# A change to a kernel

A Trainium2 kernel in raw Bass. Each change is traced through the code before it is run; then its result is given, and at the end why.

## The inputs

From the reference program:

~~~python
D_MODEL = 1024
BATCH = 1
SEQ = 1024
DEPTH = 2
N_MIXERS = 2
RMS_EPS = 1e-6
SB_HEADS = 8
SB_HEAD_DIM = D_MODEL // SB_HEADS
SB_WIDTH = SB_HEADS * SB_HEAD_DIM
Q_BLOCK = 128
HG_HEAD_K = 128
HG_HEADS = D_MODEL // HG_HEAD_K
HG_HEAD_V = D_MODEL // HG_HEADS
HG_KEY_WIDTH = HG_HEADS * HG_HEAD_K
HG_VALUE_WIDTH = HG_HEADS * HG_HEAD_V
CHUNK = 64
kernel_name = "hybrid_stickbreaking_hgrn2_trunk"
_drawn_inputs = setup_inputs
def setup_inputs(seed: int = 0) -> dict:
    key = jax.random.key(seed)
    ks = jax.random.split(key, 12)
    n_a = (DEPTH + 1) // 2
    n_b = DEPTH // 2
    def normal(k, shape, scale):
        return jax.random.normal(k, shape, jnp.float32) * scale
    return {
        "x": normal(ks[0], (BATCH, SEQ, D_MODEL), 1.0),
        "sb_norm": 1.0 + normal(ks[1], (n_a, D_MODEL), 0.02),
        "sb_w_in": normal(ks[2], (n_a, D_MODEL, 4 * SB_WIDTH), D_MODEL ** -0.5),
        "sb_q_gain": 1.0 + normal(ks[3], (n_a, SB_HEAD_DIM), 0.02),
        "sb_k_gain": 1.0 + normal(ks[4], (n_a, SB_HEAD_DIM), 0.02),
        "sb_w_out": normal(ks[5], (n_a, SB_WIDTH, D_MODEL), SB_WIDTH ** -0.5),
        "hg_norm": 1.0 + normal(ks[6], (n_b, D_MODEL), 0.02),
        "hg_w_in": normal(ks[7], (n_b, D_MODEL, 2 * HG_KEY_WIDTH + 2 * HG_VALUE_WIDTH), D_MODEL ** -0.5),
        "hg_o_gain": 1.0 + normal(ks[8], (n_b, HG_HEAD_V), 0.02),
        "hg_w_out": normal(ks[9], (n_b, HG_VALUE_WIDTH, D_MODEL), HG_VALUE_WIDTH ** -0.5),
        "hg_lb_logits": normal(ks[10], (DEPTH, HG_KEY_WIDTH), 0.1),
    }
def setup_inputs(seed=0):
    import zlib
    import numpy as np
    out = dict(_drawn_inputs(seed))
    spreads = {}
    factors = {'sb_norm': 4.118,
     'sb_q_gain': 8.0,
     'sb_k_gain': 8.0,
     'hg_norm': 3.879,
     'hg_o_gain': 5.51,
     'hg_lb_logits': 8.0}
    for name, (base, spread) in spreads.items():
        noise = np.random.default_rng([zlib.crc32(name.encode()), seed]).standard_normal(out[name].shape)
        drawn = base * np.exp(spread * noise) if base else spread * noise
        out[name] = __import__('jax').numpy.asarray(drawn.astype(out[name].dtype))
    for name, factor in factors.items():
        out[name] = (out[name] * factor).astype(out[name].dtype)
    return out
~~~

## The kernel

This version passes the check below. Parts that the changes do not touch are left out, as marked.

~~~python
from contextlib import ExitStack
import concourse.bass as bass
from concourse import mybir
ALU = mybir.AluOpType
ACT = mybir.ActivationFunctionType
AX = mybir.AxisListType
F32 = mybir.dt.float32
F32R = mybir.dt.float32r
I32 = mybir.dt.int32
P = 128
D_MODEL = 1024
SEQ = 1024
KT = D_MODEL // P
TILES = SEQ // P
HEADS = D_MODEL // P
# ... lines 16 to 23 left out
def build_trunk(nc, x, sb_norm, sb_w_in, sb_q_gain, sb_k_gain, sb_w_out,
# ... lines 25 to 27 left out
    mixed = nc.dram_tensor("mixed_scratch", (2, HEADS, P, SEQ), F32).ap()
    h1 = nc.dram_tensor("h1_scratch", (SEQ, D_MODEL), F32).ap()
    w_out_hi = nc.dram_tensor("w_out_hi_scratch", (2, D_MODEL, D_MODEL), F32).ap()
    w_out_lo = nc.dram_tensor("w_out_lo_scratch", (2, D_MODEL, D_MODEL), F32).ap()
    with ExitStack() as ctx:
        def sb(name, shape, dt=F32, into=ctx):
            return into.enter_context(nc.sbuf_tensor(name, shape, dt))
        consts = {
            "ident": sb("ident", [P, P]),
# ... lines 37 to 70 left out
        p_pair = [ctx.enter_context(nc.psum_tensor(f"p_pair{i}", [P, 4, P], F32)) for i in range(2)]
# ... lines 72 to 74 left out
        with ExitStack() as first_layer:
            ut_hi = sb("ut_hi", [P, KT, SEQ], F32R, first_layer)
            ut_lo = sb("ut_lo", [P, KT, SEQ], F32R, first_layer)
# ... lines 78 to 87 left out
            next_hi = ctx.enter_context(nc.sbuf_tensor("next_hi", [P, KT, SEQ], F32R, side="right"))
            next_lo = ctx.enter_context(nc.sbuf_tensor("next_lo", [P, KT, SEQ], F32R, side="right"))
# ... lines 90 to 120 left out
        last = act.activation(hi, source, ACT.Copy)
# ... lines 122 to 125 left out
        last = dve.tensor_tensor(lo, source, hi.bitcast(F32), ALU.subtract)
# ... lines 127 to 139 left out
def load_first_residuals(sp, stage, residual, link):
    for i in range(2):
        sp.dma_start(flat(stage[2 + i]), residual[i * P:(i + 1) * P, :]).then_inc(link["r_loaded"][i], 16)
def multiply_row(pe, banks, parts, tile, w_hi, w_lo, link, h):
    pe.wait_ge(link["m_ready"], tile + 1 if h < EARLY else 3)
    pe.wait_ge(link["row_loaded"][h], 32)
    for half in range(2):
        cols = slice(half * HALF, (half + 1) * HALF)
        matmul_exact(pe, banks[half][:, :, :].rearrange("p a b -> p (a b)"), parts["hi"][tile][:, h, :],
# ... lines 149 to 153 left out
    return bass.AP(tensor=whole.tensor, offset=whole.offset,
                   ap=[whole.ap[0], [HALF + half, 2], [2 * half, HALF // (2 * half)], [1, half]])
def rights(t, half):
    whole = t[:, :]
    return bass.AP(tensor=whole.tensor, offset=whole.offset + half,
                   ap=[whole.ap[0], [HALF - half, 2], [2 * half, HALF // (2 * half)], [1, half]])
def left_ends(t, half):
    whole = t[:, :]
    return bass.AP(tensor=whole.tensor, offset=whole.offset + half - 1,
                   ap=[whole.ap[0], [HALF + 1, 2], [2 * half, HALF // (2 * half)], [0, half]])
def right_ends(t, half):
    whole = t[:, :]
    return bass.AP(tensor=whole.tensor, offset=whole.offset + 2 * half - 1,
                   ap=[whole.ap[0], [HALF - (2 * half - 1), 2], [2 * half, HALF // (2 * half)], [0, half]])
def shared_lefts(t, half):
    whole = t[:, :]
    return bass.AP(tensor=whole.tensor, offset=whole.offset,
                   ap=[whole.ap[0], [half, 2], [2 * half, HALF // (2 * half)], [1, half]])
# ... lines 172 to 181 left out
def flat(t):
    return t[:, :, :].rearrange("p a b -> p (a b)")
def load_raw_half(sp, m_in, w_out, link, group, j):
# ... lines 185 to 188 left out
    sp.dma_start(flat(m_in[0])[:, cols], rows).then_inc(link["w_raw_loaded"][i], 16)
def split_half_hi(act, m_in, link, group, j):
    i, cols = split_rows(j)
    act.wait_ge(link["w_raw_loaded"][i], (group * 2 + j // 2) * 16 + 16)
    act.activation(flat(m_in[1])[:, cols].bitcast(F32R), flat(m_in[0])[:, cols],
                   ACT.Copy).then_inc(link["w_hi_made"], 1)
def split_half_lo(dve, m_in, link, group, j):
    _, cols = split_rows(j)
    dve.wait_ge(link["w_hi_made"], group * 4 + j + 1)
    dve.tensor_tensor(flat(m_in[0])[:, cols].bitcast(F32R), flat(m_in[0])[:, cols], flat(m_in[1])[:, cols],
                      ALU.subtract).then_inc(link["w_lo_made"], 1)
def store_half(sp, m_in, w_out, link, group, j):
    i, cols = split_rows(j)
    sp.wait_ge(link["w_lo_made"], group * 4 + j + 1)
    for part in range(2):
        sp.dma_start(w_out[1 + part][bass.ds((group * 2 + j // 2) * P, P), cols],
                     flat(m_in[1 - part])[:, cols]).then_inc(link["w_parts_stored"][i], 16)
# ... lines 206 to 222 left out
def build_attention(nc, c, small_inputs, x, gain, stage, m_in, link, w_in, w_out, ut_hi, ut_lo,
# ... lines 224 to 266 left out
    with ExitStack() as ctx:
        def sb(name, shape, dt=F32):
            return ctx.enter_context(nc.sbuf_tensor("a_" + name, shape, dt))
# ... lines 270 to 274 left out
        squares = [sb(f"squares{i}", [P, P]) for i in range(2)]
# ... lines 276 to 279 left out
        qt_hi = [sb(f"qt_hi{b}", [P, SEQ], F32R) for b in range(2)]
        qt_lo = [sb(f"qt_lo{b}", [P, SEQ], F32R) for b in range(2)]
        kt_hi = [sb(f"kt_hi{b}", [P, SEQ], F32R) for b in range(2)]
        kt_lo = [sb(f"kt_lo{b}", [P, SEQ], F32R) for b in range(2)]
        v_hi = [sb(f"v_hi{b}", [P, TILES, P], F32R) for b in range(2)]
        v_lo = [sb(f"v_lo{b}", [P, TILES, P], F32R) for b in range(2)]
        gated = [sb(f"gated{b}", [P, SEQ]) for b in range(2)]
        beta = [sb(f"beta{i}", [P, SEQ]) for i in range(2)]
        skip = [sb(f"skip{i}", [P, SEQ + 1]) for i in range(2)]
        wt_hi = sb("wt_hi", [P, TILES, 2, P], F32R)
        wt_lo = sb("wt_lo", [P, TILES, 2, P], F32R)
        diagonal = sb("diagonal", [P, SEQ + 1])
# ... lines 292 to 299 left out
        p_z = [flat(bank) for bank in p_pair] + [psum("p_z2", [P, HALF])[:, :]]
# ... lines 301 to 346 left out
        def turn_events(plan, projects, first_head):
            events = []
            for i in range(USES):
                for when in ("before", "after"):
                    if when == "after" and projects and i >= 3 and i % 2 == 1:
                        events.append(("qk", (i - 3) // 2))
# ... lines 353 to 378 left out
        def known_first(h):
            return isinstance(h, int) and h <= 0
# ... lines 381 to 451 left out
        def _(act):
# ... lines 453 to 465 left out
            def square_x(i):
# ... lines 467 to 471 left out
                act.activation(x_squares, x_tile[i % 2][:, :], ACT.Square,
# ... lines 473 to 530 left out
            def step(h, b, plan, projects):
                n, nb = h + 1, 1 - b
                for i in range(USES):
# ... lines 534 to 541 left out
                    if projects and i >= 3 and i % 2 == 1:
# ... lines 543 to 548 left out
                        bank = turn_bank(plan, ("qk", m))
# ... lines 550 to 589 left out
        def _(dve):
# ... lines 591 to 605 left out
            def norm_x(i):
# ... lines 607 to 612 left out
                dve.scalar_tensor_tensor(out=normed[i % 2][:, 0:D_MODEL], in0=x_tile[i % 2][:, :],
                                         scalar=x_inv_rms[i % 2][:, 0:1], in1=gain_rows,
                                         op0=ALU.mult, op1=ALU.mult).then_inc(normed_ready, 1)
# ... lines 616 to 622 left out
            def weigh(h, i):
# ... lines 624 to 628 left out
                dve.tensor_tensor_scan(chain, chain, diagonal[:, SEQ - width:SEQ + 1][:, ::-1], 0.0, ALU.mult,
                                       ALU.add).then_inc(scan_done, 1)
                dve.wait_ge(scan_done, TILES * h + i + 1)
                dve.tensor_tensor(beta[i % 2][:, 0:width], beta[i % 2][:, 0:width],
                                  skip[i % 2][:, 1:width + 1], ALU.mult).then_inc(weights_ready, 1)
# ... lines 634 to 662 left out
            def gate_outputs(h, b, g):
# ... lines 664 to 666 left out
                dve.tensor_tensor(gated[b][:, cols], gated[b][:, cols],
                                  p_o[:, :, :].rearrange("p a b -> p (a b)"),
                                  ALU.mult).then_inc(o_gated, 1)
            def finish_gate(n, nb, i, t):
                cols = slice(t * HALF, (t + 1) * HALF)
                dve.wait_ge(gate_sigmoid, GATE * n + t + 1)
                dve.tensor_tensor(gated[nb][:, cols], gated[nb][:, cols], p_wide[i % 2],
                                  ALU.mult).then_inc(gate_ready, 1)
            def step(h, b, plan, projects):
                n, nb = h + 1, 1 - b
                for i in range(USES):
# ... lines 678 to 681 left out
                    if known_first(n) and i == 1:
                        dve.wait_ge(qk_gains_loaded, 16 * 2)
                        dve.scalar_tensor_tensor(out=c["qk_gain"][:, :], in0=c["q_gain"][:, :],
                                                 scalar=float(P) ** 0.5, in1=c["k_gain"][:, :],
                                                 op0=ALU.mult, op1=ALU.mult).then_inc(dve_made, 1)
                    if known_first(n) and i == NAT:
                        dve.wait_ge(small_loaded, 16 * 3)
                        dve.tensor_scalar(c["o_scale"][:, :], c["o_gain"][:, :], float(P) ** 0.5, None,
                                          ALU.mult)
# ... lines 691 to 693 left out
                    if projects and i >= 3 and i % 2 == 1:
# ... lines 695 to 698 left out
                        bank = turn_bank(plan, ("qk", m))
# ... lines 700 to 702 left out
                        dve.scalar_tensor_tensor(out=kt_lo[nb][:, cols],
                                                 in0=bank[:, 2:4, :].rearrange("p a b -> p (a b)"),
                                                 scalar=c["qk_gain"][:, 0:1], in1=kt_hi[nb][:, cols].bitcast(F32),
                                                 op0=ALU.mult, op1=ALU.subtract).then_inc(qk_ready, 1)
                    kind, t = projection(plan, i)
                    if projects and kind == "qkv":
# ... lines 709 to 713 left out
                        for part in range(2):
                            dve.tensor_tensor_reduce(squares[part][:, :], raw[t % 4][:, part, :],
                                                     raw[t % 4][:, part, :], 1.0, 0.0, ALU.mult, ALU.add,
# ... lines 717 to 744 left out
        def _(pool):
            def rms_of_x(i):
                pool.wait_ge(x_sum_ready, i + 1)
                pool.tensor_scalar(x_mean_sq[i % 2][:, :], x_sum_sq[i % 2][:, :], 1.0 / D_MODEL, RMS_EPS,
                                   ALU.mult, ALU.add).then_inc(x_mean_ready, 1)
# ... lines 750 to 755 left out
            pool.memset(c["ident"][:, :], 0.0).then_inc(pool_made, 1)
            pool.wait_ge(pool_made, 2)
            pool.affine_select(out=c["ident"][:, :], in_=c["ident"][:, :], compare_op=ALU.not_equal, fill=1.0,
# ... lines 759 to 762 left out
            for i in range(2):
                pool.memset(skip[i][:, SEQ:SEQ + 1], 1.0).then_inc(pool_made, 1)
            pool.memset(diagonal[:, :], 0.0).then_inc(pool_made, 1)
            rms_of_x(1)
            def step(h, b, plan, projects):
# ... lines 768 to 770 left out
                for i in range(NAT):
                    if known_first(n) and i + 2 < TILES:
                        rms_of_x(i + 2)
                    if known_first(n) and i == NAT - 1:
                        pool.wait_ge(pool_made, 7)
                        pool.tensor_copy(diagonal[:, SEQ - P:SEQ], c["ident"][:, :]).then_inc(pool_made, 1)
# ... lines 777 to 780 left out
                    pool.tensor_tensor(mean_sq[i % 2][:, :], sum_sq[i % 2][:, :], c["head_eps"][:, 0:2],
                                       ALU.add).then_inc(mean_ready, 1)
# ... lines 783 to 788 left out
                    pool.tensor_tensor(rms[:, 2:3], rms[:, 0:1], c["minus_one"][:, :], ALU.mult).then_inc(rms_ready, 1)
# ... lines 790 to 792 left out
                    pool.tensor_tensor(k_scaled[i % 4][:, :], raw[i % 4][:, 1, :], rms[:, 1:2].to_broadcast([P, P]),
                                       ALU.mult).then_inc(k_ready, 1)
            heads(pool, step)
        @block.tensor
        def _(pe):
# ... lines 798 to 813 left out
            def keep_running(count):
                for _ in range(count):
                    pe.transpose(p_o[:, 0, :], c["ident"][:, :], c["ident"][:, :])
            def turn_x(i):
                pe.wait_ge(normed_ready, i + 1)
                for half in range(2):
# ... lines 820 to 822 left out
                    for q in range(4):
                        kt = 4 * half + q
                        last = pe.transpose(p_z[use % 3][:, q * P:(q + 1) * P], normed[i % 2][:, kt * P:(kt + 1) * P],
                                            c["ident"][:, :])
                    last.then_inc(x_turned, 1)
            def turn_qk(h, m, plan):
                n = h + 1
                pe.wait_ge(k_ready, 2 * (NAT * n + 2 * m + 2))
                bank_is_read(h, plan, ("qk", m))
                bank = turn_bank(plan, ("qk", m))
                for t in range(2):
                    pe.transpose(bank[:, t, :], raw[(2 * m + t) % 4][:, 0, :], c["ident"][:, :])
                    last = pe.transpose(bank[:, 2 + t, :], k_scaled[(2 * m + t) % 4][:, :], c["ident"][:, :])
# ... lines 836 to 854 left out
            def turn_weights(h, plan, d, j):
                pe.wait_ge(weights_ready, TILES * of_head(h, 0, d)[0] + j + 1)
                for u in range(Z_UNITS[j]):
# ... lines 858 to 860 left out
                    for s in range(blocks.start, blocks.stop):
                        last = pe.transpose(turn_bank(plan, event)[:, s - blocks.start, :],
                                            beta[j % 2][:, s * P:(s + 1) * P], c["ident"][:, :])
# ... lines 864 to 948 left out
def build_output_projection(nc, tag, c, stage, m_in, link, mixed, w_hi, w_lo, residual, dst,
# ... lines 950 to 955 left out
    with ExitStack() as ctx:
        def sb(name, shape, dt=F32):
            return ctx.enter_context(nc.sbuf_tensor(f"{tag}_{name}", shape, dt))
# ... lines 959 to 961 left out
        h_tile = [flat(stage[2 + i]) if i < 2 else h_rows[i % 2][:, :] for i in range(TILES)]
        p_y = [flat(bank) for bank in p_proj + p_pair]
        if gain is not None:
            gain_rows = sb("gain_rows", [P, D_MODEL])
            normed = [sb(f"normed{i}", [P, D_MODEL]) for i in range(2)]
            squares = normed
# ... lines 968 to 1023 left out
        def _(act):
# ... lines 1025 to 1029 left out
            for i in range(TILES + 1):
                if gain is None and i + 3 < TILES:
                    mixed_hi(i + 3)
                if gain is not None and i < TILES:
# ... lines 1034 to 1039 left out
                    act.activation(squares[i % 2][:, :], h_tile[i], ACT.Square,
# ... lines 1041 to 1054 left out
        def _(dve):
# ... lines 1056 to 1061 left out
            def add_residual(i):
                dve.wait_ge(r_loaded[i % 2], 16 * (i // 2 + 1))
                for half in range(2):
                    cols = slice(half * HALF, (half + 1) * HALF)
                    dve.wait_ge(y_done, 2 * i + half + 1)
                    dve.tensor_tensor(h_tile[i][:, cols], h_tile[i][:, cols],
                                      p_y[(2 * i + half) % 4], ALU.add).then_inc(h_ready, 1)
            add_residual(0)
            for i in range(TILES + 1):
# ... lines 1071 to 1081 left out
                if gain is not None and i < TILES:
# ... lines 1083 to 1088 left out
                    dve.scalar_tensor_tensor(out=normed[i % 2][:, :], in0=h_tile[i],
                                             scalar=inv_rms[i % 2][:, 0:1], in1=gain_rows[:, :],
                                             op0=ALU.mult, op1=ALU.mult).then_inc(normed_ready, 1)
# ... lines 1092 to 1102 left out
        def _(pool):
            if gain is None:
                return
            for i in range(TILES):
                pool.wait_ge(sum_ready, i + 1)
                pool.tensor_scalar(mean_sq[i % 2][:, :], sum_sq[i % 2][:, :], 1.0 / D_MODEL, RMS_EPS,
                                   ALU.mult, ALU.add).then_inc(mean_ready, 1)
# ... lines 1110 to 1115 left out
        def _(pe):
# ... lines 1117 to 1124 left out
            def turn_tile(j):
                pe.wait_ge(normed_ready, j + 1)
                for half in range(2):
                    if j >= 1:
                        pe.wait_ge(lo_ready, 2 * (j - 1) + half + 1)
                    for q in range(4):
                        kt = 4 * half + q
                        last = pe.transpose(turned[half][:, q, :], normed[j % 2][:, kt * P:(kt + 1) * P],
                                            c["ident"][:, :])
# ... lines 1134 to 1152 left out
                pe.wait_ge(m_ready, split_count(i))
                for half in range(2):
                    pe.wait_ge(h_ready, 2 * i + half - 3)
                    product(i, half, range(HEADS)).then_inc(y_done, 1)
                    if gain is not None and half == 0:
                        turn_tile(i - 2)
            if gain is not None:
                turn_tile(TILES - 2)
                project_first_half(0, KT - 2)
                turn_tile(TILES - 1)
                project_first_half(0, KT)
                project_first_half(1, KT)
def build_hgrn(nc, c, stage, m_in, link, w, w_in, w_out, ut_hi, ut_lo,
               w_qf_hi, w_qf_lo, w_ig_hi, w_ig_lo, parts, p_proj, p_pair, mixed, residual):
    L = len(LEVELS)
    MASKED = L - 1
# ... lines 1169 to 1174 stand in the diff
        def psum(name, shape):
            return ctx.enter_context(nc.psum_tensor("g_" + name, shape, F32))
        def sem(name):
            return ctx.enter_context(nc.semaphore("g_" + name))
        q = [sb(f"q{b}", [P, SEQ]) for b in range(2)]
        k = [sb(f"k{b}", [P, SEQ]) for b in range(2)]
        prefix = [sb(f"prefix{b}", [P, SEQ]) for b in range(2)]
        suffix = sb("suffix", [P, SEQ])
        value = [sb(f"value{b}", [P, TILES, P]) for b in range(2)]
        gate = [sb(f"gate{b}", [P, TILES, P]) for b in range(2)]
        q_right = [sb(f"q_right{i}", [P, HALVES]) for i in range(2)]
        k_left = [sb(f"k_left{i}", [P, HALVES]) for i in range(2)]
        score_rows = [sb(f"scores{b}", [P, SEQ]) for b in range(2)]
        level_mask = sb("level_mask", [P, MASKED, HALF])
        scores = [rows[:, :].rearrange("p (m t) -> p m t", m=TILES) for rows in score_rows]
        q_chunk = sb("q_chunk", [P, SEQ])
# ... lines 1191 to 1196 stand in the diff
        squares = [sb(f"squares{i}", [P, P]) for i in range(2)]
        sum_sq = sb("sum_sq", [P, TILES])
        sum_eps = sb("sum_eps", [P, TILES])
        inv_rms = sb("inv_rms", [P, TILES])
        out_turned = sb("out_turned", [P, SEQ])
        waits_taken = sb("waits_taken", [P, 1])
        p_wide = [bank[:, :, :].rearrange("p a b -> p (a b)") for bank in p_proj]
        p_level = [psum(f"p_level{i}", [P, HALF]) for i in range(2)]
        p_misc = [psum(f"p_misc{i}", [P, 4, P]) for i in range(2)] + p_pair
        p_last = [bank[:, :].rearrange("p (a b) -> p a b", b=P) for bank in p_level]
        w_loaded, w_hi_ready, w_ready = w["w_loaded"], w["w_hi_ready"], w["w_ready"]
        proj_done = w["proj_done"]
        q_sigmoid = sem("q_sigmoid")
        q_ready = sem("q_ready")
        f_sigmoid = sem("f_sigmoid")
        fk_ready = sem("fk_ready")
        ig_copied = sem("ig_copied")
        gate_ready = sem("gate_ready")
        masks_made = sem("masks_made")
        masks_spread = sem("masks_spread")
# ... lines 1217 to 1222 left out
        chunk_ready = sem("chunk_ready")
# ... lines 1224 to 1234 left out
        o_turned = sem("o_turned")
        out_ready = sem("out_ready")
# ... lines 1237 to 1245 left out
            step(HEADS - 1, 1, True, False)
        def tile_masks(first, count):
            whole = level_mask[:, :, :].rearrange("p n (e c) -> p (n e) c", e=2)
            return whole[:, :, first * P // 2:(first + count) * P // 2]
        def level_bank(level):
            return p_level[level % 2]
        def wide(n, i):
            if known_first(n) and i < 4:
                return p_wide[i // 2] if i % 2 == 0 else flat(p_pair[i // 2])
            return p_wide[i % 2]
        def projected(n, i):
            if known_first(n) and i < 4:
                return [1, 3, 2, 4][i]
            return USES * n + i + 1
        def known_first(h):
# ... lines 1261 to 1266 stand in the diff
            def load_out(r):
                if r < KT - 1:
                    sp.wait_ge(link["rows_free"], r + 1)
                else:
                    sp.wait_ge(proj_done, USES * HEADS)
                load_w_out(sp, ut_hi, ut_lo, w_out, link, r)
            def load(h, p):
                if not known_first(h):
                    sp.wait_ge(w_ready[p], h)
                load_columns(sp, stage, w_in, h, p).then_inc(w_loaded[p], 16)
            def store(h):
                sp.wait_ge(out_ready, 2 * h + 2)
                sp.dma_start(mixed[bass.ds(h, 1), :, :].rearrange("o p s -> p (o s)"),
                             out_turned[:, :]).then_inc(out_stored, 16)
            for h in range(1, 3):
# ... lines 1282 to 1305 left out
        def _(act):
# ... lines 1307 to 1325 left out
            def copy_keys(h):
                for u in range(2):
                    act.wait_ge(k_turned_done, 2 * h + u + 1)
                    if not known_first(h):
                        act.wait_ge(update_done, 2 * h)
                    act.activation(k_turned[:, 4 * u:4 * u + 4 - u, :], p_misc[u][:, 0:4 - u, :],
                                   ACT.Copy).then_inc(k_turned_ready, 1)
            def copy_values_and_gates(b, i):
                both = p_wide[i % 2][:, :].rearrange("p (t a v) -> p t a v", t=2, a=2)
                tiles = slice(2 * (i - 4), 2 * (i - 4) + 2)
                act.activation(value[b][:, tiles, :], both[:, :, 0, :], ACT.Copy)
                act.activation(gate[b][:, tiles, :], both[:, :, 1, :], ACT.Sigmoid).then_inc(ig_copied, 1)
            def square_outputs(h):
                for m in range(TILES):
                    act.wait_ge(o_ready, TILES * h + m + 1)
                    if m >= 2 or not known_first(h):
                        act.wait_ge(sums_ready, TILES * h + m - 1)
                    if m == 0 and not known_first(h):
                        act.wait_ge(rms_ready, 2 * h - 1)
                    act.activation(squares[m % 2][:, :], o[:, m, :], ACT.Square,
                                   accum_out=sum_sq[:, m:m + 1]).then_inc(sums_ready, 1)
            def last_head_hi(u):
                act.wait_ge(o_turned, 2 * (HEADS - 1) + u + 1)
                act.activation(parts["last_hi"][:, 4 * u:4 * u + 4, :], in_tile_order(p_last[u], 4 * u), ACT.Copy,
                               scale=c["o_scale"][:, 0:1]).then_inc(link["last_hi_ready"], 1)
            def finish(h, b):
                copy_keys(h)
                place_last(h, b)
                split_mixed_hi(act, m_in, parts, link, 2)
                square_outputs(h)
                split_mixed_hi(act, m_in, parts, link, 3)
                for u in range(2):
                    last_head_hi(u)
            def step(h, b, mixes, projects):
                if not projects:
                    finish(h, b)
                    return
                n, nb = h + 1, 1 - b
                early = isinstance(n, int) and n < 2
                last_head = isinstance(n, int) and n == HEADS - 1
                for i in range(USES):
# ... lines 1367 to 1373 left out
                    if mixes and projects and i == 3:
                        place_last(h, b)
                    if mixes and i == 4:
                        copy_keys(h)
                    if mixes and i == 6:
# ... lines 1379 to 1384 left out
                    elif projects:
                        act.wait_ge(proj_done, projected(n, i))
                        cols = slice((i % 2) * HALF, (i % 2 + 1) * HALF)
                        if i == 0 and not early:
                            act.wait_ge(state_ready, (TILES - 1) * (n - 1))
                            act.wait_ge(o_gated, n - 1)
                            act.wait_ge(chunk_ready, n - 1)
# ... lines 1392 to 1401 left out
                    if mixes and i == 7:
                        for u in range(2):
                            act.wait_ge(o_turned, 2 * h + u + 1)
                            if u == 0 and not known_first(h):
                                act.wait_ge(out_stored, 16 * h)
                            act.activation(out_turned[:, u * HALF:(u + 1) * HALF].rearrange("p (a b) -> p a b", b=P),
                                           in_tile_order(p_misc[2 + u], 4 * u), ACT.Copy,
                                           scale=c["o_scale"][:, 0:1]).then_inc(out_ready, 1)
# ... lines 1410 to 1413 left out
        def _(dve):
# ... lines 1415 to 1421 left out
            def prepare(h, b, level):
                half = LEVELS[level]
                pre, suf = prefix[b], suffix
                if level == 0:
# ... lines 1426 to 1429 left out
                    else:
                        dve.wait_ge(chunk_ready, h)
# ... lines 1432 to 1442 left out
                else:
                    dve.tensor_tensor(k_out, k_in, lefts(suf, half), ALU.mult).then_inc(prepared, 1)
                    dve.wait_ge(doubled, 2 * (L * h + level))
                dve.tensor_tensor(q_out, rights(q[b], half), rights(pre, half),
                                  ALU.mult).then_inc(prepared, 1)
# ... lines 1448 to 1451 left out
                else:
                    dve.tensor_tensor(lefts(suf, half), lefts(suf, half), right_ends(pre, half),
                                      ALU.mult).then_inc(doubled, 1)
                dve.wait_ge(prepared, 2 * (L * h + level) + 2)
                dve.wait_ge(doubled, 2 * (L * h + level) + 1)
                dve.tensor_tensor(rights(pre, half), rights(pre, half), left_ends(pre, half),
                                  ALU.mult).then_inc(doubled, 1)
            def place(h, b, level):
                half = LEVELS[level]
                bank = level_bank(level)
                dve.wait_ge(level_done, L * h + level + 1)
                if level == 0 and not (isinstance(h, int) and h < 2):
                    dve.wait_ge(o_done, 2 * (h - 1))
                if level >= 1:
                    dve.wait_ge(level_placed, MASKED * h + level)
                dve.memset(waits_taken[:, :], 0.0)
                dve.wait_ge(masks_spread, 2)
                mask = level_mask[:, level, :].bitcast(I32).rearrange("p (e b r) -> p e b r", e=2, r=half)
                dve.copy_predicated(rights(score_rows[b], half), mask,
                                    bank[:, :].rearrange("p (e b r) -> p e b r", e=2, r=half)
                                    ).then_inc(level_placed, 1)
            def chunk_keys(h, b):
                dve.wait_ge(doubled, 2 * L * (h + 1))
# ... lines 1475 to 1481 stand in the diff
                dve.tensor_tensor(q_chunk[:, :], q[b][:, :], prefix[b][:, :], ALU.mult).then_inc(chunk_ready, 1)
            def states(h, b, banks):
                for m in range(TILES - 1):
                    bank = banks[m // 4][:, m % 4, :]
                    dve.wait_ge(update_done, 2 * h + m // 4 + 1)
                    if m == 0:
                        if not known_first(h):
                            dve.wait_ge(o_done, 2 * h)
                        dve.tensor_copy(state[:, 1, :], bank).then_inc(state_ready, 1)
                    else:
                        dve.wait_ge(state_ready, (TILES - 1) * h + m)
                        dve.scalar_tensor_tensor(out=state[:, m + 1, :], in0=state[:, m, :],
# ... lines 1494 to 1502 stand in the diff
                                             in1=p_misc[m // 4][:, m % 4, :], op0=ALU.mult,
                                             op1=ALU.add).then_inc(o_ready, 1)
            def finish_gates(h, b, i):
                dve.wait_ge(ig_copied, 4 * h + i - 3)
                tiles = slice(2 * (i - 4), 2 * (i - 4) + 2)
                both = p_wide[i % 2][:, :].rearrange("p (t a v) -> p t a v", t=2, a=2)
                dve.tensor_tensor(gate[b][:, tiles, :], gate[b][:, tiles, :], both[:, :, 1, :],
                                  ALU.mult).then_inc(gate_ready, 1)
            def gate_outputs(h, b):
                dve.wait_ge(rms_ready, 2 * h + 2)
                dve.wait_ge(gate_ready, 4 * h + 4)
                for m in range(TILES):
# ... lines 1515 to 1527 stand in the diff
                                         in0=in_tile_order(p_last[u], 4 * u), scalar=c["o_scale"][:, 0:1],
                                         in1=parts["last_hi"][:, 4 * u:4 * u + 4, :].bitcast(F32),
                                         op0=ALU.mult, op1=ALU.subtract).then_inc(link["last_ready"], 1)
            def finish(h, b):
                prepare(h, b, 5)
                prepare(h, b, 6)
                chunk_keys(h, b)
# ... lines 1535 to 1543 stand in the diff
                for u in range(2):
                    last_head_lo(u)
            def step(h, b, mixes, projects):
                if not projects:
                    finish(h, b)
                    return
                n, nb = h + 1, 1 - b
                last_head = isinstance(n, int) and n == HEADS - 1
                for i in range(USES):
                    if mixes and projects and i < 3:
                        prepare(h, b, 4 + i)
                        place(h, b, 3 + i)
# ... lines 1556 to 1563 stand in the diff
                        if i == 7:
                            place(n, nb, 2)
                        prepare(n, nb, {4: 0, 5: 1, 6: 3, 7: 4}[i])
                    if last_head and i in (4, 5):
# ... lines 1568 to 1573 stand in the diff
                        outputs(h, b)
                    if projects and not last_head and i >= 5:
                        place(n, nb, i - 5)
                    if last_head and i >= 5:
                        place(n, nb, {5: 0, 6: 1, 7: 3}[i])
                    if mixes and i == 7:
                        gate_outputs(h, b)
                    if projects and i in (1, 2):
                        split_lo(n, i + 1)
                    if projects and i in (4, 5) and not last_head:
                        split_lo(n + 1, i - 4)
                    if projects:
                        cols = slice((i % 2) * HALF, (i % 2 + 1) * HALF)
                        if i < 2:
                            dve.wait_ge(q_sigmoid, 2 * n + i + 1)
                            dve.tensor_tensor(q[nb][:, cols], q[nb][:, cols], wide(n, i),
                                              ALU.mult).then_inc(q_ready, 1)
                        elif i < 4:
                            dve.wait_ge(f_sigmoid, 2 * n + i - 1)
                            scale = c["one_minus_lower"][:, bass.ds(n, 1)]
                            dve.tensor_scalar(prefix[nb][:, cols], prefix[nb][:, cols], scale,
                                              c["lower"][:, bass.ds(n, 1)], ALU.mult, ALU.add)
                            dve.tensor_scalar(k[nb][:, cols], k[nb][:, cols], scale, None,
                                              ALU.mult).then_inc(fk_ready, 1)
                        elif not last_head or i < 6:
                            finish_gates(n, nb, i)
                        elif i == 7:
                            for use in (6, 7):
# ... lines 1602 to 1607 stand in the diff
            pool.memset(tile_masks(0, 1), 1.0).then_inc(masks_made, 1)
            pool.wait_ge(masks_made, 1)
            for n, half in enumerate(LEVELS[:MASKED]):
                for e in range(2):
                    mask = level_mask[:, n, e * HALF // 2:e * HALF // 2 + P // 2]
                    mask = mask.rearrange("p (b r) -> p b r", r=half)
                    pool.affine_select(out=mask, in_=mask, compare_op=ALU.is_ge, fill=0.0, base=-e * half,
                                       pattern=[[-2 * half, P // 2 // half], [0, half]],
                                       channel_multiplier=1).then_inc(masks_made, 1)
                    pool.wait_ge(masks_made, 2 + 2 * (2 * n + e))
                    pool.affine_select(out=mask, in_=mask, compare_op=ALU.is_gt, fill=0.0, base=half + e * half,
                                       pattern=[[2 * half, P // 2 // half], [0, half]],
                                       channel_multiplier=-1).then_inc(masks_made, 1)
            for i in range(2):
                pool.memset(score_rows[i][:, :], 0.0).then_inc(masks_made, 1)
            def step(h, b, mixes, projects):
                if not mixes:
# ... lines 1625 to 1628 left out
                pool.tensor_tensor(sum_eps[:, :], sum_sq[:, :], c["head_eps"][:, :], ALU.add).then_inc(rms_ready, 1)
# ... lines 1630 to 1635 left out
        def _(pe):
# ... lines 1637 to 1641 left out
                    pe.wait_ge(last_placed, h)
                elif level == 1 and not known_first(h):
                    pe.wait_ge(level_placed, MASKED * h)
                bank = level_bank(level)[:, :].rearrange("p (e m t) -> p e m t", e=2, m=TILES // 2)
                right = q_right[level % 2][:, :].rearrange("p (e m t) -> p e m t", e=2, m=TILES // 2)
                for m in range(TILES // 2):
                    last = pe.matmul(bank[:, :, m, :], k_left[level % 2][:, m * P:(m + 1) * P], right[:, :, m, :],
                                     start=True, stop=True)
                last.then_inc(level_done, 1)
            def turn_keys(h):
                pe.wait_ge(k_chunk_ready, h + 1)
                if not known_first(h):
                    pe.wait_ge(o_ready, TILES * h)
                for u in range(2):
                    for m in range(4 - u):
                        last = pe.transpose(p_misc[u][:, m, :],
# ... lines 1658 to 1670 stand in the diff
                    for m in range(4 * u, min(4 * u + 4, TILES - 1)):
                        last = pe.matmul(banks[u][:, m % 4, :], k_turned[:, m, :], value[b][:, m, :],
                                         start=True, stop=True)
# ... lines 1674 to 1679 stand in the diff
                        last = pe.matmul(dst, scores[b][:, m, :], value[b][:, m, :], start=True,
                                         stop=(m == 0))
                        if m > 0:
                            pe.wait_ge(state_ready, (TILES - 1) * h + m)
                            last = pe.matmul(dst, q_chunk[:, m * P:(m + 1) * P], state[:, m, :],
                                             start=False, stop=True)
                    last.then_inc(o_done, 1)
            def turn_outputs(h, banks):
                pe.wait_ge(o_gated, h + 1)
                for u in range(2):
                    pe.wait_ge(state_ready, (TILES - 1) * (h + 1))
                    for m in range(4):
                        last = pe.transpose(banks[u][:, m, :], o[:, 4 * u + m, :], c["ident"][:, :])
                    last.then_inc(o_turned, 1)
            def last_tiles(i):
                def partial(tile, kt):
# ... lines 1696 to 1715 left out
                    partial(6, kt)
                    last = partial(7, kt)
                    last.then_inc(link["rows_free"] if kt < KT - 1 else proj_done, 1)
            def rows(tiles, r):
                for tile in tiles:
                    multiply_row(pe, (p_proj, p_pair)[tile], parts, tile, ut_hi, ut_lo, link, r)
            def finish(h, b):
                pe.wait_ge(gate_ready, 4 * HEADS)
                rows((0,), 0)
                pe.wait_ge(out_ready, 2 * h)
                rows((1,), 0)
                multiply_level(h, 5)
                rows((0, 1), 1)
                turn_keys(h)
                multiply_level(h, 6)
                rows((0,), 2)
# ... lines 1732 to 1742 stand in the diff
                turn_outputs(h, p_last)
                rows((0, 1), 6)
            def step(h, b, mixes, projects):
                if not projects:
                    finish(h, b)
                    return
                n, nb = h + 1, 1 - b
                last_head = isinstance(n, int) and n == HEADS - 1
                for i in range(USES):
                    if projects:
                        if i in (0, 1) and not known_first(n):
                            pe.wait_ge(gate_ready, 4 * (n - 1) + 3 + i)
                        if i in (2, 3) and not known_first(n):
                            pe.wait_ge(q_ready, 2 * n + i - 1)
                        if i == 4 and known_first(n):
# ... lines 1758 to 1776 left out
                                last = matmul_exact(pe, wide(n, i), w_qf_hi[:, kt, i // 2, :],
                                                    w_qf_lo[:, kt, i // 2, :], ut_hi[:, kt, cols],
                                                    ut_lo[:, kt, cols], kt == 0, kt == KT - 1)
                        else:
                            for t in range(2):
                                tile = 2 * (i - 4) + t
                                rows = slice(tile * P, (tile + 1) * P)
                                for kt in range(KT):
                                    last = matmul_exact(pe, p_wide[i % 2][:, t * 2 * P:(t + 1) * 2 * P],
                                                        ut_hi[:, kt, rows], ut_lo[:, kt, rows],
                                                        w_ig_hi[:, kt, :, :].rearrange("p a b -> p (a b)"),
                                                        w_ig_lo[:, kt, :, :].rearrange("p a b -> p (a b)"),
                                                        kt == 0, kt == KT - 1)
                        if not (last_head and i >= 6):
                            last.then_inc(proj_done, 1)
                    if mixes and projects and i < 3:
# ... lines 1793 to 1809 stand in the diff
                        turn_outputs(h, p_misc[2:4])
            for h in range(-1, HEADS):
                step(h, h % 2, h >= 0, h < HEADS - 1)
_INS = ["x", "sb_norm", "sb_w_in", "sb_q_gain", "sb_k_gain", "sb_w_out",
        "hg_norm", "hg_w_in", "hg_o_gain", "hg_w_out", "hg_lb_logits"]
def kernel(**inputs):
    import numpy as _np
    import concourse.bacc as _bacc
    from concourse import mybir as _mybir
    from concourse.bass_utils import run_bass_kernel_spmd as _run
    nc = _bacc.Bacc("TRN2", target_bir_lowering=False, num_devices=1, dynamic_dma_scratch_size=1024)
    arrays, args = {}, []
    for name in _INS:
        a = _np.ascontiguousarray(inputs[name])
        arrays[f"in_{name}_dram"] = a
        args.append(nc.dram_tensor(f"in_{name}_dram", a.shape, _mybir.dt.from_np(a.dtype), kind="ExternalInput").ap())
# ... lines 1826 to 1829 left out
~~~

## The check

Each version is built for the chip and then run in the instruction-level simulator with its race detector on. The run must end, and the outputs must be finite and agree with the reference within bounds. A version can fail by a data race, a semaphore race, a deadlock, NaN or inf, wrong values, a read of memory that it has not written, or a refusal by the build. The simulator fills memory that was never written with NaN and refuses most reads of bytes that still belong to an earlier tile.

## Change 1, to the kernel above

~~~diff
--- before.py
+++ after.py
@@ -1169,6 +1169,8 @@
     SPLIT_AT = [3, 4, 6, 7]
     HALVES = SEQ // 2
     USES = 8
+    BLOCK = 32
+    PARTIALS = SEQ // BLOCK
     with ExitStack() as ctx:
         def sb(name, shape, dt=F32):
             return ctx.enter_context(nc.sbuf_tensor("g_" + name, shape, dt))
@@ -1191,6 +1193,8 @@
         k_chunk = sb("k_chunk", [P, SEQ])
         qk = sb("qk", [P, SEQ])
         self_score = sb("self_score", [P, TILES])
+        same_row = sb("same_row", [P, BLOCK])
+        same_block = sb("same_block", [P, P // BLOCK])
         k_turned = sb("k_turned", [P, TILES, P])
         state = sb("state", [P, TILES, P])
         o = sb("o", [P, TILES, P])
@@ -1261,6 +1265,8 @@
             return isinstance(h, int) and h <= 0
         def splits_rows(h):
             return not isinstance(h, int)
+        def self_steps(h, steps):
+            return 4 * h + steps + 2
         block = ctx.enter_context(nc.Block())
         @block.sync
         def _(sp):
@@ -1475,7 +1481,7 @@
                 if not known_first(h):
                     dve.wait_ge(o_done, 2 * h)
                     dve.wait_ge(k_turned_done, 2 * h)
-                    dve.wait_ge(self_done, 2 * h)
+                    dve.wait_ge(self_done, h)
                 dve.tensor_tensor(k_chunk[:, :], k[b][:, :], suffix[:, :], ALU.mult).then_inc(k_chunk_ready, 1)
             def chunk_queries(h, b):
                 dve.tensor_tensor(qk[:, :], q[b][:, :], k[b][:, :], ALU.mult)
@@ -1494,9 +1500,7 @@
                                                  scalar=prefix[b][:, tile_end(m):tile_end(m) + 1], in1=bank,
                                                  op0=ALU.mult, op1=ALU.add).then_inc(state_ready, 1)
             def outputs(h, b):
-                dve.wait_ge(self_ready, 2 * h + 2)
-                if not known_first(h):
-                    dve.wait_ge(o_turned, 2 * h)
+                dve.wait_ge(self_ready, self_steps(h, 4))
                 for m in range(TILES):
                     dve.wait_ge(o_done, 2 * h + m // 4 + 1)
                     dve.scalar_tensor_tensor(out=o[:, m, :], in0=value[b][:, m, :], scalar=self_score[:, m:m + 1],
@@ -1515,13 +1519,24 @@
                     ins = dve.scalar_tensor_tensor(out=o[:, m, :], in0=o[:, m, :], scalar=inv_rms[:, m:m + 1],
                                                    in1=gate[b][:, m, :], op0=ALU.mult, op1=ALU.mult)
                 ins.then_inc(o_gated, 1)
-            def sum_self_scores(h, banks):
+            def fold_self_products(h):
+                dve.wait_ge(chunk_ready, h + 1)
+                if not known_first(h):
+                    dve.wait_ge(o_turned, 2 * h)
+                dve.transpose(flat(o), qk[:, :]).then_inc(self_ready, 1)
+                dve.wait_ge(self_ready, self_steps(h, 1))
+                dve.tensor_reduce(qk[:, :PARTIALS], flat(o).rearrange("p (n i) -> p n i", i=BLOCK), AX.X,
+                                  ALU.add).then_inc(self_ready, 1)
+            def pick_self_scores(h, banks):
+                picked = qk[:, PARTIALS:2 * PARTIALS].rearrange("p (m n) -> p m n", m=TILES)
+                sums = banks[1][:, 3, :PARTIALS].rearrange("p (m n) -> p m n", m=TILES)
+                dve.wait_ge(self_done, h + 1)
+                dve.tensor_tensor(picked, sums, same_block[:, :].unsqueeze(1).broadcast_to([P, TILES, P // BLOCK]),
+                                  ALU.mult).then_inc(self_ready, 1)
+                dve.wait_ge(self_ready, self_steps(h, 3))
                 if not known_first(h):
                     dve.wait_ge(o_ready, TILES * h)
-                for u in range(2):
-                    dve.wait_ge(self_done, 2 * h + u + 1)
-                    dve.tensor_reduce(self_score[:, 4 * u:4 * u + 4], banks[u][:, :, :], AX.X,
-                                      ALU.add).then_inc(self_ready, 1)
+                dve.tensor_reduce(self_score[:, :], picked, AX.X, ALU.add).then_inc(self_ready, 1)
             def last_head_lo(u):
                 dve.wait_ge(link["last_hi_ready"], u + 1)
                 dve.scalar_tensor_tensor(out=parts["last_lo"][:, 4 * u:4 * u + 4, :],
@@ -1535,9 +1550,10 @@
                 place(h, b, 4)
                 place(h, b, 5)
                 chunk_queries(h, b)
-                sum_self_scores(h, p_misc)
                 states(h, b, p_last)
+                fold_self_products(h)
                 split_mixed_lo(dve, m_in, parts, link, 2)
+                pick_self_scores(h, p_last)
                 outputs(h, b)
                 gate_outputs(h, b)
                 split_mixed_lo(dve, m_in, parts, link, 3)
@@ -1556,8 +1572,7 @@
                     if mixes and projects and i == 3:
                         chunk_keys(h, b)
                         chunk_queries(h, b)
-                    if mixes and i == 4:
-                        sum_self_scores(h, p_misc[2:4])
+                        fold_self_products(h)
                     if projects and not last_head and i >= 4:
                         prepare(n, nb, i - 4)
                     if last_head and i >= 4:
@@ -1568,6 +1583,7 @@
                         split_mixed_lo(dve, m_in, parts, link, i - 4)
                     if mixes and i == 5:
                         states(h, b, p_misc[2:4])
+                        pick_self_scores(h, p_misc[2:4])
                     if last_head and i == 5:
                         prepare(n, nb, 2)
                     if mixes and i == 6:
@@ -1602,6 +1618,10 @@
                                 finish_gates(n, nb, use)
                     if splits_rows(h) and i in SPLIT_AT:
                         split_half_lo(dve, m_in, link, h - 1, SPLIT_AT.index(i))
+            by_block = c["ident"][:, :].rearrange("p (n j) -> p n j", j=BLOCK)
+            dve.tensor_reduce(same_row[:, :], by_block.rearrange("p n j -> p j n"), AX.X,
+                              ALU.add).then_inc(self_ready, 1)
+            dve.tensor_reduce(same_block[:, :], by_block, AX.X, ALU.add).then_inc(self_ready, 1)
             heads(dve, step)
         @block.gpsimd
         def _(pool):
@@ -1658,13 +1678,11 @@
                                             k_chunk[:, (4 * u + m) * P:(4 * u + m + 1) * P],
                                             c["ident"][:, :])
                     last.then_inc(k_turned_done, 1)
-            def turn_self_products(h, banks):
-                pe.wait_ge(chunk_ready, h + 1)
-                for u in range(2):
-                    for m in range(4):
-                        last = pe.transpose(banks[u][:, m, :], qk[:, (4 * u + m) * P:(4 * u + m + 1) * P],
-                                            c["ident"][:, :])
-                    last.then_inc(self_done, 1)
+            def sum_self_products(h, banks):
+                pe.wait_ge(self_ready, self_steps(h, 2))
+                pe.matmul(banks[1][:, 3, :PARTIALS],
+                          same_row[:, :].unsqueeze(1).broadcast_to([P, P // BLOCK, BLOCK]),
+                          qk[:, :PARTIALS], start=True, stop=True).then_inc(self_done, 1)
             def update(h, b, banks):
                 for u in range(2):
                     pe.wait_ge(k_turned_ready, 2 * h + u + 1)
@@ -1674,6 +1692,7 @@
                     last.then_inc(update_done, 1)
             def mix_values(h, b):
                 pe.wait_ge(last_placed, h + 1)
+                pe.wait_ge(chunk_ready, h + 1)
                 for u in range(2):
                     for m in range(4 * u, 4 * u + 4):
                         dst = p_misc[u][:, m % 4, :]
@@ -1732,11 +1751,10 @@
                 pe.wait_ge(level_placed, MASKED * HEADS)
                 pe.wait_ge(last_placed, HEADS)
                 pe.wait_ge(k_turned_ready, 2 * HEADS)
-                turn_self_products(h, p_misc)
                 update(h, b, p_last)
                 rows((1,), 2)
-                pe.wait_ge(self_ready, 2 * HEADS)
                 mix_values(h, b)
+                sum_self_products(h, p_last)
                 rows((0, 1), 3)
                 rows((0, 1), 4)
                 rows((0, 1), 5)
@@ -1793,17 +1811,16 @@
                         multiply_level(h, 4 + i)
                     if mixes and i == 3:
                         turn_keys(h)
-                        if not known_first(h):
-                            pe.wait_ge(out_ready, 2 * h)
-                        turn_self_products(h, p_misc[2:4])
                     if projects and not last_head and i >= 4:
                         multiply_level(n, i - 4)
                     if last_head:
                         for level in {4: [0], 5: [1], 6: [2, 3], 7: [4]}.get(i, []):
                             multiply_level(n, level)
                     if mixes and i == 4:
-                        pe.wait_ge(self_ready, 2 * h + 2)
+                        if not known_first(h):
+                            pe.wait_ge(out_ready, 2 * h)
                         update(h, b, p_misc[2:4])
+                        sum_self_products(h, p_misc[2:4])
                     if mixes and i == 5:
                         mix_values(h, b)
                     if mixes and i == 7:
~~~

### Trace

1. Hunks in order.
 - Constants: BLOCK=32, PARTIALS=1024/32=32.
 - New SBUF: `same_row` [128,32] and `same_block` [128,4], 144 bytes per partition together.
 - `self_steps(h, steps)` = 4h+steps+2, for semaphore `self_ready`.
 - `chunk_keys`: the `self_done` wait goes from 2h to h.
 - `outputs`: waits `self_ready` step 4; its `o_turned` wait is removed.
 - `fold_self_products` (DVE): transposes `qk` into `o`, then reduces into `qk[:, :32]`.
 - `pick_self_scores` (DVE): reads `banks[1][:, 3, :32]`, writes `qk[:, 32:64]` and `self_score`.
 - DVE finish and step: new placement. Two startup reduces make the masks.
 - PE: `sum_self_products` replaces the transposes, with one `self_done` per head. `mix_values` gains a `chunk_ready` wait. The `out_ready` wait moves to i==4. The `self_ready` waits before `update` and before `mix_values` in finish are removed.

2. Is the arithmetic right? DVE transposes 32x32 blocks, so `o[32a+i, 32n+j] = qk[32a+j, 32n+i]`. The reduce over j leaves in `qk[32a+i, n]` the sum over partitions of block a for column 32n+i. `same_row[p,j]` is 1 where p%32==j. The matmul therefore gives, at output partition p and column N, the full sum for t=32N+p%32. With N=4m+n, `same_block[p,n]` keeps n=p//32, so t=128m+p. For p=37, m=7: n=1, N=29, t=928+5=933=896+37. The layout is right.

3. Are the new operands legal? The matmul takes 128 stationary columns (4x32, the outer step 0) and 32 moving columns, fp32 from SBUF. Its output is [128,32] within one bank. Its later dimensions stay in the partition's row. The pick's `tensor_tensor` has one PSUM input, within the one-PSUM-input rule. The transpose is SBUF to SBUF, with both dimensions multiples of 32. Nothing printed refuses these.

4. Do the `self_ready` counts hold? The startup reduces give 2. Head 0 adds the transpose (3), fold reduce (4), multiply (5) and last reduce (6). The waits are 3, 4 (PE), 5 and 6. Head 3 starts at 14 and waits 15, 16, 17, 18. Head 7 ends at 34, which is `self_steps(7, 4)`. All increments are DVE's, in order. `self_done` rises to h+1 after head h, matching pick's h+1 and the next `chunk_keys` wait. The PE's value of 4 covers `same_row`; the fold's wait on 3 covers `same_block`.

5. Can `o` be scratch during i==3? Its previous reader on PE is `turn_outputs(h-1)`, closed by `dve.wait_ge(o_turned, 2 * h)` in the fold. ACT's squares finished before that head's `rms_ready`, which precedes gating. The fold reduce reads `o` after step 1, and `outputs` writes it only after step 4.

6. Is `qk` reused safely? The next `chunk_queries` follows `dve.wait_ge(self_done, h)`, so the previous PE read has ended. The `qk` product precedes the increment on `q_chunk`; the fold waits `chunk_ready` h+1. The pick waits step 3 before reading `picked`. `self_score` is rewritten after `o_ready` reaches 8h.

7. What did the removed waits protect? `mix_values` lost the chunk ordering that `turn_self_products` gave, and has it back in its own `chunk_ready` wait. ACT's read of `p_misc[2:4]` from head h-1 is closed by `out_ready` 2h before `update`. At h=0 the older projection reads precede DVE's `chunk_keys`, which reaches PE through `k_chunk_ready`, `k_turned_done` and `k_turned_ready`. In finish, `p_misc[0:2]` was released when ACT copied the keys, and `k_turned_ready` 16 is waited.

8. Is there a cycle in finish? PE does update, row 2, mix, sum. DVE does states, fold, split, pick. Of PE's work in finish, states need only `update_done`; mix needs `state_ready`; sum needs the fold; pick needs the sum. The fold waits `o_turned` 14, already reached. In a steady step the PE's i==4 sum needs the i==3 fold, which needs nothing later from PE. No cycle appears.

9. Does the new PSUM write share a bank with a live read? In steady steps PE runs `update(h, b, p_misc[2:4])` and then `sum_self_products(h, p_misc[2:4])`. Update fills columns 0..2 of `banks[1]` (m=4,5,6) and raises `update_done` to 2h+2. The new matmul then writes columns 0..31 of slot 3 in that same 2 KiB bank, on all four quadrants, waiting only for `self_steps(h, 2)`.
 DVE reaches `states` at i==5. For m=4 it waits `update_done` 2h+2 and then reads `banks[1][:, 0, :]`. The wait that includes the matmul, `self_done` h+1, is in `pick_self_scores`, after all seven state reads.
 At h=0: `update_done`=2 lets m=4, 5 and 6 read, while the matmul after it is released by `self_ready`=4 and not by any state read.

10. Does another edge order the pair? The fold is before `states` on DVE, so `self_ready` does not put the matmul after the reads. `multiply_level(n, 0)` precedes `update` on PE, so its semaphore does not cover the matmul. The projection of use 5 follows the matmul, but DVE consumes it after `states`. No printed line supplies either direction. Finish differs: its fold follows `states`, so its sum is ordered after those reads.

11. Does disjointness of bytes save it? The Trainium skill's PSUM page says a TensorE write and a VectorE read on one bank and quadrant collide even in disjoint columns, and wants the guard by bank. The matmul usually runs right behind update while DVE is still on m=0..3, so actual overlap may be rare. A check by ordering at bank level sees the pair at each of heads 0 to 6; one by bytes or by time may not.

12. Weighing: values, counts, scratch reuse and finish hold. The one fault found is the unordered PE write and DVE reads in `p_pair[1]` during steady steps. The forecast is a PSUM bank conflict, with real uncertainty over whether bytes in separate columns are reported.

Verdict before the run: it fails with a data race (chance of passing: 48 in 100).

### Result

The version was refused by the build.

~~~text
AssertionError: matmul: the stationary operand (lhsT) lowers to [[32, 128], [0, 4], [1, 32]], which must be a [K, M] pattern with exactly one free dimension (got 3 dims including the partition dim); slice or rearrange lhsT so its free dims merge (the compiler back end: "RHS AP can only have one free dimension")
  line 1655, in build_hgrn: @block.tensor
  line 1829, in _: step(h, h % 2, h >= 0, h < HEADS - 1)
  line 1823, in step: sum_self_products(h, p_misc[2:4])
  line 1683, in sum_self_products: pe.matmul(banks[1][:, 3, :PARTIALS],
~~~

## Trying a fix

The builder refuses the stationary operand of `sum_self_products`. `same_row` has row length 32, so `same_row[:, :].unsqueeze(1).broadcast_to([P, P // BLOCK, BLOCK])` lowers to `[[32, 128], [0, 4], [1, 32]]`: 128 partitions, four repeats at step 0, 32 columns. Steps 0 and 1 cannot merge, so there are two free dimensions where one is allowed; step 3 missed this limit. The change introduced that operand. A repair that keeps this single matmul must supply 128 real columns with `p % 32 == j % 32`. Four startup reduces can write them into `k_turned[:, TILES - 1, :]`, which no printed line uses: the copies and `update` stop at slot 6. This needs no further SBUF, while a wider `same_row` would add 384 bytes. No other printed matmul has a repeated stationary operand. The bank conflict of step 9 would show next, so `sum_self_products` moves before `update`, whose `update_done` then covers it too.

~~~diff
--- before.py
+++ after.py
@@ -1194,7 +1194,7 @@
         qk = sb("qk", [P, SEQ])
         self_score = sb("self_score", [P, TILES])
-        same_row = sb("same_row", [P, BLOCK])
         same_block = sb("same_block", [P, P // BLOCK])
         k_turned = sb("k_turned", [P, TILES, P])
+        same_row = k_turned[:, TILES - 1, :]
         state = sb("state", [P, TILES, P])
         o = sb("o", [P, TILES, P])
@@ -1620,6 +1620,8 @@
                         split_half_lo(dve, m_in, link, h - 1, SPLIT_AT.index(i))
             by_block = c["ident"][:, :].rearrange("p (n j) -> p n j", j=BLOCK)
-            dve.tensor_reduce(same_row[:, :], by_block.rearrange("p n j -> p j n"), AX.X,
-                              ALU.add).then_inc(self_ready, 1)
+            for n in range(P // BLOCK):
+                last = dve.tensor_reduce(same_row[:, n * BLOCK:(n + 1) * BLOCK],
+                                         by_block.rearrange("p n j -> p j n"), AX.X, ALU.add)
+            last.then_inc(self_ready, 1)
             dve.tensor_reduce(same_block[:, :], by_block, AX.X, ALU.add).then_inc(self_ready, 1)
             heads(dve, step)
@@ -1682,5 +1684,5 @@
                 pe.wait_ge(self_ready, self_steps(h, 2))
                 pe.matmul(banks[1][:, 3, :PARTIALS],
-                          same_row[:, :].unsqueeze(1).broadcast_to([P, P // BLOCK, BLOCK]),
+                          same_row,
                           qk[:, :PARTIALS], start=True, stop=True).then_inc(self_done, 1)
             def update(h, b, banks):
@@ -1820,6 +1822,6 @@
                         if not known_first(h):
                             pe.wait_ge(out_ready, 2 * h)
+                        sum_self_products(h, p_misc[2:4])
                         update(h, b, p_misc[2:4])
-                        sum_self_products(h, p_misc[2:4])
                     if mixes and i == 5:
                         mix_values(h, b)
~~~

The stationary operand becomes 128 partitions by 128 columns at step 1, one free dimension. Startup still adds 2 to `self_ready`, so every later count holds. The early sum needs only the fold at i==3, so it adds no cycle, and the state reads of `banks[1]` now follow it through `update_done`. The remaining risks are a left-out line that likely would touch slot 7 of `k_turned`, and an ordering or value fault in the untested fold. Chance of passing: 73 in 100.

The patched version passed the check.

The run confirms that a stationary operand with 128 real columns builds, and that the whole patched version passes; it was not run on a chip. The patch cures the refusal. "The bank conflict of step 9 would show next" was not shown: the reorder was never tested alone. It gives up `update` starting before the fold. That slot 7 of `k_turned` is free rests partly on left-out lines. A `[P, P]` tensor for `same_row` is another place.

## Why change 1 failed

The deciding rule comes from the builder's message: the free dimensions of a stationary operand have to merge into one. With a run of 32 inside, merging needs an outer step of 32, and a broadcast gives 0. Before the change the self products were turned by `pe.transpose`, on plain 128-column slices of `qk` and `c["ident"][:, :]`, with no repeat in any operand.

The trace in hindsight. Step 3 went wrong at "Nothing printed refuses these." It had written down the deciding shape, "(4x32, the outer step 0)", then took the absence of a printed prohibition as permission. The forecast of step 12 and the verdict, a data race, missed for the same reason: the build stops before any race can be seen. Stationary operands whose expression is printed, such as `k_left[level % 2][:, m * P:(m + 1) * P]` or `k_turned[:, m, :]`, have one contiguous free run, which was a warning though not the rule itself.

Steps 9 to 11 describe a second fault, in the order of `update` and `sum_self_products`. That reading holds on the printed waits, but no run tested it, since the failing version was never built. The patched version does not have it: it issues `sum_self_products` before `update`, so `update_done`, raised by later matmuls that complete in program order, puts the write before the reads of that bank in `states`. Before the change, in steady steps, the self products were turned and summed before `update`, with `pe.wait_ge(self_ready, 2 * h + 2)` in front of it.

To carry over. When a matmul's stationary operand is built with a broadcast or rearrange, write out its [step, count] list and check that the free dimensions merge into one; a step of 0 ahead of a unit-step run does not.
